# Two decoder layers: attention, retention, gated mixing, squared-ReLU MLP, RMS norm

A Trainium2 kernel in Tile, and a series of changes to it. Each change is traced through the code, then its result is given.

For each of two layers the kernel streams weight units from DRAM in the fixed order of `unit_order`, splits each into a high and a low part, and forms most products on TensorE from three matmuls accumulated in PSUM. VectorE and ScalarE evacuate the banks, while attention and retention run as background generators that `advance` steps between matmul groups. For the entries of `PARKED`, `raws_ahead` loads two raw weight chunks into tiles of tag `big`, and `sums_ahead` combines them and writes four parts to a DRAM tile in `park`, which `load_part` reads when that pair comes up. The hook `ahead` sums one loaded entry and loads the next. The scheduler orders engines by the reads and writes it traces on each tile, and tags with a fixed number of slots bound how many tiles live at once.

## The inputs

The reference program's inputs, by name, type and shape:

~~~text
x: float32 [1, 512, 1024]
g_mix: float32 [2, 1024]
w_in: float32 [2, 1024, 5888]
sinks: float32 [2, 8]
w_a: float32 [2, 512, 1024]
w_b: float32 [2, 1024, 1024]
w_out: float32 [2, 1024, 1024]
g_mlp: float32 [2, 1024]
w_up: float32 [2, 1024, 4096]
w_down: float32 [2, 4096, 1024]
g_final: float32 [1024]
~~~

## The kernel

This version passes the check below. Parts that the changes do not touch are left out, as marked.

~~~python
from contextlib import ExitStack
from functools import partial
import numpy as np
import concourse.bass as bass
import concourse.tile as tile
from concourse import mybir
from concourse._compat import with_exitstack
from concourse.masks import make_identity
F32 = mybir.dt.float32
F32R = mybir.dt.float32r
AF = mybir.ActivationFunctionType
ALU = mybir.AluOpType
AX = mybir.AxisListType
PSUM = bass.MemoryType.PSUM
P = 128
T = 512
D = 1024
KD = D // P
DEPTH = 2
NB = T // P
HEAD_DIM = 64
N_Q = 8
N_KV = 2
RET_HEADS = 4
RET_QK = 128
RET_V = 256
D_FF = 4096
EPS = 1e-6
MASKED = -3.0e38
O_Q = 0
O_K = O_Q + N_Q * HEAD_DIM
O_V = O_K + N_KV * HEAD_DIM
O_RQ = O_V + N_KV * HEAD_DIM
O_RK = O_RQ + RET_HEADS * RET_QK
O_RV = O_RK + RET_HEADS * RET_QK
O_RG = O_RV + RET_HEADS * RET_V
O_GA = O_RG + RET_HEADS * RET_V
O_GB = O_GA + D
N_IN = 46
UNIT = 1024
WARM = 10
PACE = 0.8
DEEP = 3
DELAY = 2
ASIDE = 48
FIRST_WIDE, LAST_WIDE = 6, 32
BETWEEN = (0, 2, 4, 5)
PARKED = (("w_b", 0), ("w_b", 2), ("w_out", 2), ("w_out", 4), ("w_out", 6))
H = T // 2
CROSSED = (0, 1, 4, 5, 2, 3, 6, 7)
def unit_order():
    def plain(name, *at):
        return [(name, i) for i in range(*at)]
    def pairs(src, *firsts):
        return [("pair", j, part, src) for j in firsts for part in range(4)]
    order = plain("w_in", 26) + plain("w_a", 4) + plain("w_in", 26, 46)
    order += pairs("w_b", 0, 2) + plain("w_b", 4, 8)
    order += plain("w_out", 2) + pairs("w_out", 2, 4, 6)
    for what, q, i in mlp_sequence():
        if what == "first":
            order += plain("w_up", 4)
        elif what == "pair":
            order += pairs("w_up", 8 * q + 2 * i)
        elif what == "down":
            order += plain("w_down", 8 * q + 2 * i, 8 * q + 2 * i + 2)
        else:
            order += plain("w_down", 8 * q, 8 * q + 8)
    return order
def mlp_sequence():
    seq = [("first", 0, 0), ("pair", 0, 2), ("pair", 0, 3)]
    for q in range(3):
        for i in range(4):
            seq += [("down", q, i), ("pair", q + 1, i)]
    return seq + [("last", 3, 0)]
def wide(chunk):
    return FIRST_WIDE <= chunk < LAST_WIDE
class Slots:
    def __init__(self, tiles):
        self.free = [[(t, i) for i in range(4)] for t in tiles]
    def one(self):
        part = [f for f in self.free if 0 < len(f) < 4]
        f = min(part, key=len) if part else next(f for f in self.free if f)
        return f.pop(0)
    def four(self):
        i = next(i for i, f in enumerate(self.free) if len(f) == 4)
        got, self.free[i] = self.free[i], []
        return got[0][0], got
    def give(self, *slots):
        for s in slots:
            own = [f for f in self.free if f and f[0][0] is s[0]]
            if own:
                own[0].append(s)
            else:
                next(f for f in self.free if not f).append(s)
def view(slot):
    return slot[0][:, slot[1], :]
@with_exitstack
def decoder(ctx, tc, xT, x_first, w_in, w_a, w_b, w_out, w_up, w_down, tables, decay, band, triangles, g_last, out):
    nc = tc.nc
    weights = {"w_in": w_in, "w_a": w_a, "w_b": w_b, "w_out": w_out, "w_up": w_up, "w_down": w_down}
    const = ctx.enter_context(tc.tile_pool(name="const", bufs=1))
    wpool = ctx.enter_context(tc.tile_pool(name="wpool", bufs=3))
    tmp = ctx.enter_context(tc.tile_pool(name="tmp", bufs=6))
    small = ctx.enter_context(tc.tile_pool(name="small", bufs=6))
    dram = ctx.enter_context(tc.tile_pool(name="dram", bufs=1, space=bass.MemoryType.DRAM))
    ps_mm = ctx.enter_context(tc.tile_pool(name="ps_mm", bufs=5, space=PSUM))
    ps_aux = ctx.enter_context(tc.tile_pool(name="ps_aux", bufs=3, space=PSUM))
    def f32(ap):
        return ap.bitcast(F32)
    def temp(name="t"):
        return tmp.tile([P, T], F32, tag="t", name=name)
    def big(name, dtype=F32):
        return tmp.tile([P, 2, T], dtype, tag="big", name=name, bufs=7)
    def bank(pool, name):
        return pool.tile([P, T], F32, tag=pool.name, name=name)
    n_gain, n_sink = 2 * DEPTH * KD, DEPTH * N_Q
    little_x = const.tile([P, P + KD * T], F32, name="x")
    gain = little_x[:, P - n_gain : P]
    sink = little_x[:, P - n_gain - n_sink : P - n_gain]
    eps, half, keep = (little_x[:, a : a + n] for a, n in ((0, 1), (8, N_KV), (16, P // 2)))
    keep = keep.bitcast(mybir.dt.uint8)
    x = little_x[:, P:].rearrange("p (k t) -> p k t", t=T)
    slots = Slots([const.tile([P, 4, T], F32R, name=f"r{i}") for i in range(14)])
    spill, aside = (dram.tile([P, KD, T], F32, name=n) for n in ("spill", "aside"))
    order = [(layer, *u) for layer in range(DEPTH) for u in unit_order()]
    raws, parts, homes = {}, {}, []
    state = {"next": 0, "loaded": 0, "split": 0}
    def halves(i):
        return (slice(0, UNIT // 2), slice(UNIT // 2, UNIT)) if i < 3 else (slice(0, UNIT),)
    last_low = []
    def raw_tile():
        return wpool.tile([P, UNIT], F32, tag="raw", name="raw")
    x_next = [1]
    def load_x():
        k = x_next[0]
        x_next[0] += 1
        nc.sync.dma_start(x[:, k, :], xT[:, k, :])
# ... lines 138 to 151 left out
    LEFT, RIGHT = slice(0, UNIT // 2), slice(UNIT // 2, UNIT)
    park = {at: dram.tile([P, 4, T], F32, name="park_%s_%d" % at) for at in PARKED}
    def is_parked(i):
        return order[i][1] == "pair" and (order[i][4], order[i][2]) in park
    def load_part(i):
# ... lines 157 to 170 left out
        elif part == 1:
            raws[i] = big("raw2").rearrange("p a t -> p (a t)")
            nc.sync.dma_start(raws[i][:, RIGHT], one[:, RIGHT])
    def raws_ahead(layer, src, j):
        two = [big("ahead").rearrange("p a t -> p (a t)") for _ in range(2)]
        for b, w in enumerate(two):
            nc.sync.dma_start(w, weights[src][layer, j + b])
        return two
    def sums_ahead(src, j, two):
        w1, w2 = two
        s1 = temp("ahead1")
        nc.vector.tensor_tensor(s1, w2[:, RIGHT], w2[:, LEFT], ALU.add)
        nc.vector.tensor_tensor(w2[:, RIGHT], w1[:, LEFT], w2[:, RIGHT], ALU.subtract)
        nc.vector.tensor_tensor(w1[:, LEFT], s1, w1[:, LEFT], ALU.subtract)
        nc.vector.tensor_tensor(w1[:, RIGHT], w1[:, RIGHT], w1[:, LEFT], ALU.subtract)
        for n, part in enumerate((s1, w1[:, LEFT], w2[:, RIGHT], w1[:, RIGHT])):
            nc.sync.dma_start(park[src, j][:, n, :], part)
# ... lines 188 to 200 left out
    def split_until(n):
        while state["split"] < min(n, len(order)):
# ... lines 203 to 211 left out
            else:
                first = (ASIDE, ASIDE) if paired else (0, 0)
                if paired and order[i][4] == "w_up" and wide(order[i][2]):
                    first = (ASIDE, 0)
                hi, lo = (
                    wpool.tile([P, UNIT + P], F32R, tag=n, name=n)[:, a : a + UNIT] for n, a in zip(("hi", "lo"), first)
                )
            for at in (LEFT,) if paired and order[i][3] == 3 else halves(i):
# ... lines 220 to 223 left out
                last_low[:] = [nc.vector.tensor_tensor(lo[:, at], raw[:, at], f32(hi[:, at]), ALU.subtract).ins]
            raws.pop(i - 3 if paired and not is_parked(i) else i, None)
            parts[i] = (hi, lo)
            state["split"] += 1
    def unit(name, layer):
        i = state["next"]
        assert order[i][:2] == (layer, name), (order[i], layer, name)
        state["next"] += 1
        split_until(i + 3)
        return parts.pop(i)
    nc.sync.dma_start(little_x[:, P - n_gain - n_sink : P + T], x_first)
    load_until(3)
    load_x()
    ones = const.tile([P, P], F32R, name="ones")
# ... lines 238 to 243 left out
    mask = const.tile([P, 2 * P], F32, name="mask")
    nc.sync.dma_start(mask, band)
    nc.sync.dma_start(keep, triangles)
    ident = const.tile([P, P], F32, name="ident")
# ... lines 248 to 253 left out
    def products(ps, pairs, start, stop, resume=False):
        n = len(pairs)
        for i, ((ah, al), (bh, bl)) in enumerate(pairs):
            more = {"skip_group_check": True} if resume else {}
            nc.tensor.matmul(ps, ah, bh, start=start and i == 0, stop=False, **more)
            nc.tensor.matmul(ps, ah, bl, start=False, stop=False, **more)
            nc.tensor.matmul(ps, al, bh, start=False, stop=stop and i == n - 1, **more)
# ... lines 261 to 268 left out
    def new_input():
        x_homes[:] = [slots.four() for _ in range(KD // 2)]
        xs[:] = [(x_homes[k // 2][0][:, k % 2, :], x_homes[k // 2][0][:, 2 + k % 2, :]) for k in range(KD)]
    def old_input():
        for t in x_homes:
            slots.give(*t[1])
    background = []
    credit = [0.0]
    def advance(rate=1.0):
        credit[0] += rate
        while credit[0] >= 1.0:
            credit[0] -= 1.0
            while background:
                try:
                    next(background[0])
                    break
                except StopIteration:
                    background.pop(0)
    def drain():
        while background:
            advance()
    def chunk(name, layer, moving, evacuate, rate=1.0):
        hi, lo = unit(name, layer)
        n = len(moving)
        ps = bank(ps_mm, "mm")
        pairs = [((hi[:, k * P : (k + 1) * P], lo[:, k * P : (k + 1) * P]), moving[k]) for k in range(n)]
        advance(rate)
        products(ps, pairs[: n // 2], True, False)
        advance(rate)
        products(ps, pairs[n // 2 :], False, True)
        evacuate(ps)
# ... lines 300 to 311 left out
    def all_of(steps):
        for step in steps:
            step()
# ... lines 315 to 332 left out
    def sum_parts(acc, folded=True):
        sh = tmp.tile([P, T], F32R, tag="sh", name="sh", bufs=1)
# ... lines 335 to 341 left out
        sl = tmp.tile([P, T], F32R, tag="sl", name="sl", bufs=1)
        split(sh, sl, acc)
        return [sh, sl]
    def inverse_rms_apart(both, n, dest):
# ... lines 346 to 353 left out
        row = dram.tile([NB, P], F32, tag="row", name="row", bufs=2)
# ... lines 355 to 375 left out
    def scaled_input(k, which):
        split(*xs[k], x[:, k, :], gain[:, which * KD + k : which * KD + k + 1])
    def squared_input(k, which):
        if k == 0:
            acc_of[which] = tmp.tile([P, T], F32, tag="acc", name="acc", bufs=1)
        square_sum(acc_of[which], x[:, k, :], k == 0)
    class Rms:
        def __init__(self, which, folded):
            self.which, self.folded = which, folded
        def prepare(self):
            self.parts = sum_parts(acc_of.pop(self.which), self.folded)
        def finish(self):
            self.value = tmp.tile([P, T], F32, tag="rstd", name="rstd", bufs=2)
            (inverse_rms if self.folded else inverse_rms_halved)(self.parts, D, self.value)
    def end(layer, uT):
# ... lines 391 to 396 left out
        sums = [small.tile([P, 8], F32, tag="st", name="st") for _ in range(NB)]
        def turned(f, b, at=slice(0, T)):
            pt = bank(ps_aux, "xT")[:, : at.stop - at.start]
            for i, c in enumerate(range(at.start // P, at.stop // P)):
                nc.tensor.transpose(pt[:, i * P : (i + 1) * P], x[:, 4 * f + c, b * P : (b + 1) * P], ident)
            return pt
        def multiply(ps, k, b, weights, start, stop, resume=False, at=slice(0, T)):
            hi, lo = weights
            cols, rows = slice((k % 2) * T + at.start, (k % 2) * T + at.stop), slice(b * P, (b + 1) * P)
            products(ps, [(tuple(m[:, rows] for m in uT[k]), (hi[:, cols], lo[:, cols]))], start, stop, resume)
# ... lines 407 to 416 left out
        H = T // 2
        steps = [(b, at) for b in range(NB) for at in ((slice(0, T),) if b < NB - 1 else (slice(0, H), slice(H, T)))]
        def seeded(b, at):
            ps = bank(ps_mm, "mm")[:, : at.stop - at.start]
            nc.scalar.activation(ps, turned(1, b, at), AF.Copy)
            return ps
        units = [unit("w_down", layer) for _ in range(4)]
        ahead = seeded(*steps[0])
        for b, ps in enumerate(banks):
            so_far = sums[b][:, 0:1]
# ... lines 427 to 430 left out
        for i, (b, at) in enumerate(steps):
            ps = ahead
            if i + 1 < len(steps):
                ahead = seeded(*steps[i + 1])
            for k in range(KD):
                multiply(ps, k, b, units[k // 2], False, False, True, at)
# ... lines 437 to 454 left out
    def layer_body(layer):
        g_mix, g_mlp = 2 * layer, 2 * layer + 1
        rms_mix, rms_mlp = Rms(g_mix, True), Rms(g_mlp, False)
        def rstd():
            return rms_mix.value
        def forms_home():
            t = slots.four()
            form = t[0].rearrange("p a (b t) -> p (a b) t", t=H).rearrange("p (j k s) t -> p j k s t", k=2, s=2)
            return t, form
# ... lines 464 to 467 left out
            def parts_of_forms(j):
                t = by_form[2 * (j // 2) + ks // 2]
                return [t[:, :, :, s, :] for s in range(2)]
# ... lines 471 to 483 left out
        def form_of(by_form):
            return lambda j: [by_form[2 * (j // 2) + k // 2][:, j % 2, k % 2, :, :] for k in range(4)]
        def block(half, tokens):
            at = slice(tokens * H, tokens * H + H)
            return [x_homes[k // 2][0][:, k % 2 :: 2, at] for k in range(4 * half, 4 * half + 4)]
        FIRST, SECOND = slice(0, H), slice(H, T)
        def narrow_pair(pool, step, form, block, put):
            def multiply(ps, weights, left, moving, start=True):
                hi, lo = weights
                cols = [slice((0 if left else 4 * P) + k * P, (0 if left else 4 * P) + (k + 1) * P) for k in range(4)]
                pairs = [((hi[:, c], lo[:, c]), m if isinstance(m, tuple) else (m[:, 0, :], m[:, 1, :])) for c, m in zip(cols, moving)]
                products(ps, pairs, start, True, not start)
# ... lines 496 to 522 left out
        def scaled_tables(i):
            raw, t = big("rawtab"), big("tab")
            nc.sync.dma_start(raw, tables[:, 2 * i : 2 * i + 2, :])
            nc.vector.tensor_tensor(t, raw, rstd().unsqueeze(1).broadcast_to([P, 2, T]), ALU.mult)
            return [t[:, j, :] for j in range(2)]
# ... lines 528 to 545 left out
        rcol = small.tile([P, NB], F32, tag="rcol", name="rcol", bufs=2)
        def stats():
            rms_mix.finish()
            attn_tabs.extend(scaled_tables(0))
        def squares():
            for k in range(KD):
                squared_input(k, g_mix)
        def stats_first():
            rms_mix.prepare()
            stats()
        def rstd_columns():
            for b in range(NB):
                own = temp("sm")[:, :P]
                nc.vector.tensor_tensor_reduce(
                    own, rstd()[:, b * P : (b + 1) * P], ident, 1.0, 0.0, ALU.mult, ALU.add, rcol[:, b : b + 1]
                )
        def beside(g, stack, src):
            for s in range(2):
                own, other = 64 * s + 32 * g, 64 * s + 32 - 32 * g
                nc.sync.dma_start(f32(stack)[other : other + 32, :], f32(src)[own : own + 32, :])
# ... lines 566 to 574 left out
        def put_v(ps):
# ... lines 576 to 578 left out
            nc.vector.tensor_tensor(r, r if layer == 0 else ps, rstd(), ALU.mult)
            v_box.append(r)
        def turn_v():
            r = v_box.pop()
            pt = bank(ps_aux, "vT")
            for b in range(NB):
# ... lines 585 to 617 left out
        def attention():
# ... lines 619 to 657 left out
            for n in range(NB):
# ... lines 659 to 661 left out
                for c in range(4):
# ... lines 663 to 681 left out
                    s3 = sm[:, : 2 * w].rearrange("p (g k) -> p g k", g=2)
                    st = small.tile([P, 8], F32, tag="st", name="st")
                    nm, es, su, rc = (st[:, 2 * i : 2 * i + 2] for i in range(4))
                    for g in range(N_KV):
                        nc.vector.tensor_tensor_reduce(
                            s3[:, g, :],
                            ps[:, 2 * g * P : 2 * g * P + w],
                            low[:, g, :] if n == 0 else mask,
                            -(HEAD_DIM**-0.5),
                            sink[:, col + g : col + g + 1],
                            ALU.add,
                            ALU.min,
                            nm[:, g : g + 1],
                        )
                    nc.vector.tensor_tensor(es, nm, sink[:, col : col + 2], ALU.subtract)
                    for g in range(N_KV):
                        nc.scalar.activation(
                            s3[:, g, :], s3[:, g, :], AF.Exp, bias=nm[:, g : g + 1], scale=-1.0, accum_out=su[:, g : g + 1]
                        )
                    last_exp[:] = [nc.scalar.activation(es, es, AF.Exp).ins]
                    nc.vector.tensor_tensor(rc, su, es, ALU.add)
                    nc.vector.reciprocal(rc, rc)
                    if n > 0:
                        nc.vector.tensor_tensor(s3[:, :, :P], s3[:, :, :P], s3[:, :, P:], ALU.add)
                    factors = rc.unsqueeze(2).broadcast_to([P, N_KV, P])
                    nc.vector.tensor_tensor(s3[:, :, :P], s3[:, :, :P], factors, ALU.mult)
                    if ready and c == 1 + DELAY:
                        weighted(ready.pop())
                    if c % 2 == 1:
                        pend.append((n, c - 1, two))
                    if c % 2 == 1 and len(pend) > 1:
                        done = pend.pop(0)
                        transposed(*done)
                        if done[1] == 2:
                            ready.append(done[0])
                    yield
            while pend:
                transposed(*pend.pop(0))
                yield
            weighted(NB - 1)
            for t in q_t + p_t:
                slots.give(*t[1])
            slots.give(*k_s, *v_s)
        last_exp = []
        background.append(attention())
        def gate(dest):
            def put(ps):
                nc.vector.tensor_tensor(dest, ps, rstd(), ALU.mult)
                nc.scalar.activation(dest, dest, AF.Sigmoid)
            return put
        mixed = [x[:, c, :] for c in range(KD)]
        def put_gate(c):
            def put(ps):
                nc.vector.tensor_tensor(mixed[c], ps, rstd(), ALU.mult)
            return put
        for c in range(KD):
            chunk("w_in", layer, xs, put_gate(c), PACE)
        rq, rk = {}, {}
        ret_tabs = []
        def put_ret(box, h):
            def put(ps):
                if not ret_tabs:
                    ret_tabs.extend(scaled_tables(1))
                hi, lo = slots.one(), slots.one()
                split(view(hi), view(lo), rotate(ps, ret_tabs))
                box[h] = (hi, lo)
            return put
        def qk(h, rate=1.0, between=lambda: None):
            chunk("w_in", layer, xs, put_ret(rk, h), rate)
            between()
            chunk("w_in", layer, xs, put_ret(rq, h), rate)
        rv = {}
        def values(pair, between=lambda: None):
            banks = [bank(ps_mm, "rv") for _ in range(NB)]
            for u in range(4):
                hi, lo = unit("w_in", layer)
                for j in range(2):
                    k = 2 * u + j
                    cols = slice(j * T, (j + 1) * T)
                    for b, ps in enumerate(banks):
                        at = slice(b * P, (b + 1) * P)
                        products(
                            ps, [(tuple(m[:, at] for m in xs[k]), (hi[:, cols], lo[:, cols]))], k == 0, k == KD - 1
                        )
                    advance()
                if u % 2 == 0:
                    between()
            for b, ps in enumerate(banks):
                hi, lo = slots.one(), slots.one()
                split(view(hi), view(lo), ps, rcol[:, b : b + 1])
                rv[pair, b] = (hi, lo)
        rg, rg_next, rg_tiles = {}, {}, {}
        def put_rg(i):
            def put(ps):
                if i % 2 == 0:
                    two = rg_tiles[i // 2] = big("z")
                    rg[i], rg_next[i + 1] = two[:, 0, :], two[:, 1, :]
                else:
                    rg[i] = rg_next.pop(i)
                nc.vector.tensor_tensor(rg[i], ps, rstd(), ALU.mult)
                if i >= 4:
                    silu(i)
            return put
        def silu(i):
            s = temp("sig")
            nc.scalar.activation(s, rg[i], AF.Sigmoid)
            nc.vector.tensor_tensor(rg[i], rg[i], s, ALU.mult)
        ret = {}
        def at(both, part, j):
            if j == NB - 1:
                return view(both[0][2])[:, T // 2 + part * P : T // 2 + (part + 1) * P]
            return view(both[part][j])[:, : T - j * P]
        class Head:
            def __init__(self, h):
                self.h = h
            def scores(self, js):
                h = self.h
                if js[0] == 0:
                    self.dm = tmp.tile([P, T], F32, tag="acc", name="dm", bufs=1)
                    nc.sync.dma_start(self.dm, decay[:, h, :])
                    self.s = [[slots.one() for _ in range(3)] for _ in range(2)]
                (qh_, ql_), (kh_, kl_) = ([view(s) for s in box[h]] for box in (rq, rk))
                for j in js:
                    n = T - j * P
                    ps = bank(ps_aux, "ret")
                    rows = slice(j * P, (j + 1) * P)
                    s = temp("s")
                    (tile_h, at_h), (tile_l, at_l) = rq[h]
                    if j == NB - 1 and tile_h is tile_l and at_l > at_h:
                        both = tile_h[:, at_h : at_l + 1 : at_l - at_h, j * P :]
                        nc.tensor.matmul(ps[:, : 2 * P], kh_[:, rows], both, start=True, stop=True)
                        nc.tensor.matmul(
                            ps[:, :P], kl_[:, rows], qh_[:, j * P :], start=False, stop=True, skip_group_check=True
                        )
                        nc.scalar.activation(s[:, :P], ps[:, P : 2 * P], AF.Copy)
                        nc.vector.tensor_tensor(s[:, :P], s[:, :P], ps[:, :P], ALU.add)
                        nc.vector.tensor_tensor(s[:, :P], s[:, :P], self.dm[:, :P], ALU.mult)
                    else:
                        pairs = [((kh_[:, rows], kl_[:, rows]), (qh_[:, j * P :], ql_[:, j * P :]))]
                        products(ps[:, :n], pairs, True, True)
                        nc.vector.tensor_tensor(s[:, :n], ps[:, :n], self.dm[:, :n], ALU.mult)
                    split(at(self.s, 0, j), at(self.s, 1, j), s[:, :n])
                if js[-1] == NB - 1:
                    slots.give(*rq.pop(h), *rk.pop(h))
                    self.rr, self.sq = [], []
            def outputs(self, e):
                h = self.h
                ps = bank(ps_aux, "r")
                cols = slice((h % 2) * RET_V + e * P, (h % 2) * RET_V + (e + 1) * P)
                for j in range(NB):
                    vhi, vlo = (view(s) for s in rv[h // 2, j])
                    parts = [at(self.s, part, j) for part in range(2)]
                    if j < NB - 1:
                        products(ps[:, j * P :], [((vhi[:, cols], vlo[:, cols]), parts)], j == 0, j == NB - 2)
                last = bank(ps_aux, "last")
                both = view(self.s[0][2])[:, T // 2 :]
                nc.tensor.matmul(last[:, : 2 * P], vhi[:, cols], both, start=True, stop=True)
                nc.tensor.matmul(last[:, :P], vlo[:, cols], both[:, :P], start=False, stop=True, skip_group_check=True)
                if e == 0:
                    self.both = big("rr")
                r = self.both[:, e, :]
                nc.scalar.activation(r, ps, AF.Copy)
                for a in range(2):
                    nc.vector.tensor_tensor(r[:, T - P :], r[:, T - P :], last[:, a * P : (a + 1) * P], ALU.add)
                q = temp("sq")
                nc.scalar.activation(q, r, AF.Square)
                self.rr.append(r)
                self.sq.append(q)
                if e == 1:
                    slots.give(*self.s[0], *self.s[1])
                    if h % 2:
                        for j in range(NB):
                            slots.give(*rv.pop((h // 2, j)))
                    nc.vector.tensor_tensor(q, self.sq[0], q, ALU.add)
                    self.parts = sum_parts(q)
            def norm(self):
                self.inv = temp("inv")
                (inverse_rms if self.h == 3 else inverse_rms_apart)(self.parts, RET_V, self.inv)
            def finish(self):
                h = self.h
                for e in range(2):
                    z = rg.pop(2 * h + e)
                    nc.vector.tensor_tensor(z, z, self.inv, ALU.mult)
                    nc.vector.tensor_tensor(z, self.rr[e], z, ALU.mult)
                    hi, lo = slots.one(), slots.one()
                    split(view(hi), view(lo), z)
                    ret[2 * h + e] = (hi, lo)
        def retention(pair):
            two = [Head(2 * pair), Head(2 * pair + 1)]
            for head in two:
                for js in ((0, 1), (2, 3)):
                    head.scores(js)
                    yield
            two[0].outputs(0)
            yield
            two[0].outputs(1)
            yield
            two[1].outputs(0)
            yield
            yield
            two[0].norm()
            yield
            two[1].outputs(1)
            yield
            yield
            yield
            two[1].norm()
            yield
            yield
            while 4 * pair + 3 not in rg:
                yield
            for head in two:
                head.finish()
                yield
            for i in (pair, pair + 2):
                homes_r[i] = forms_home()
                by_form_r[i] = homes_r[i][1]
            sum_input(by_form_r, [rg_tiles[2 * pair], rg_tiles[2 * pair + 1]], 2 * pair)
        homes_r, by_form_r = [None] * 4, [None] * 4
        qk(0, PACE)
        for i in range(4):
            chunk("w_in", layer, xs, put_rg(i), PACE)
        drain()
        rstd_columns()
        with tc.issue_after(last_exp[0]):
            for hs in (slice(0, T // 2), slice(T // 2, T)):
                nc.scalar.activation(x[:, :, hs], x[:, :, hs], AF.Sigmoid)
            for i in range(4):
                silu(i)
        to_load, to_sum = [(layer, *at) for at in PARKED], []
        def load_ahead():
            if to_load:
                to_sum.append((*to_load[0][1:], raws_ahead(*to_load.pop(0))))
        def ahead():
            if to_sum:
                with tc.issue_after(last_low[0]):
                    sums_ahead(*to_sum.pop(0))
            load_ahead()
        load_ahead()
        load_ahead()
        qk(1)
        values(0, ahead)
        aT = [(a_h[:, c, :], a_l[:, c, :]) for c in range(4)]
        for u in range(4):
            hi, lo = unit("w_a", layer)
            for j in range(2):
                c = 2 * u + j
                ps = bank(ps_mm, "mm")
                pairs = []
                for k in range(4):
                    cols = slice(k * 256 + j * P, k * 256 + (j + 1) * P)
                    pairs.append(((hi[:, cols], lo[:, cols]), aT[k]))
                products(ps, pairs, True, True)
                nc.vector.tensor_tensor(mixed[c], mixed[c], ps, ALU.mult)
            if u % 2 == 0:
                ahead()
        for t in a_t:
            slots.give(*t[1])
        background.append(retention(0))
        qk(2, between=ahead)
        qk(3)
        values(1)
        drain()
        background.append(retention(1))
        for i in range(4, 8):
            chunk("w_in", layer, xs, put_rg(i), 1.25)
        gates, gate_tiles, fresh = [], [], []
        def put_aside(c):
            def put(ps):
                if c % 2 == 0:
                    fresh[:] = [big("gb")]
                gate(fresh[0][:, c % 2, :])(ps)
                if c % 2:
                    nc.sync.dma_start(aside[:, c - 1 : c + 1, :], fresh[0])
            return put
        for c in range(KD):
            chunk("w_in", layer, xs, put_aside(c), 1.25)
        drain()
        old_input()
        def gate_tile():
            c = len(gates)
            two = big("gate")
            nc.sync.dma_start(two, aside[:, c : c + 2, :])
            gate_tiles.append(two)
            gates.extend(two[:, j, :] for j in range(2))
        ms = {}
        def split_mixed(c, m):
            hi, lo = slots.one(), slots.one()
            split(view(hi), view(lo), m)
            ms[CROSSED[c]] = (hi, lo)
        def put_mixed(c):
            def put(ps):
                m = gates[c]
                nc.vector.tensor_tensor(m, ps, m, ALU.mult)
                nc.vector.tensor_tensor(m, m, mixed[CROSSED[c]], ALU.add)
                split_mixed(c, m)
            return put
        rT = [tuple(view(s) for s in ret[k]) for k in range(KD)]
        delayed = []
        def delayed_step():
            turn = iter(range(6))
            def step(ins):
                now = next(turn)
                if now in (2, 4) and delayed:
                    with tc.issue_after(ins):
                        delayed.pop(0)()
            return step
        def mixed_pair(c):
            gate_tile()
            two, own = gate_tiles[c // 2], CROSSED[c]
            def put(i, at, src, z):
                return nc.vector.tensor_tensor(two[:, i, at], two[:, i, at], src, ALU.mult)
            narrow_pair(ps_aux if c == 0 else ps_mm, delayed_step(), form_of(by_form_r), block_r, put)
            nc.vector.tensor_tensor(two, two, x[:, own : own + 2, :], ALU.add)
            delayed.extend(partial(split_mixed, c + i, gates[c + i]) for i in range(2))
        def block_r(half, tokens):
            at = slice(tokens * H, tokens * H + H)
            return [tuple(m[:, at] for m in rT[CROSSED[k]]) for k in range(4 * half, 4 * half + 4)]
        for c in (0, 2):
            mixed_pair(c)
        all_of(delayed)
        delayed.clear()
        for t, _ in homes_r:
            slots.give(*t[1])
        homes_m = [forms_home(), None, forms_home(), None]
        by_form_m = [h and h[1] for h in homes_m]
        sum_input(by_form_m, gate_tiles[:2], 0)
        for c in range(4, KD):
            if c % 2 == 0:
                gate_tile()
            chunk("w_b", layer, rT, put_mixed(c))
        for k in range(KD):
            slots.give(*ret.pop(k))
        homes_m[1::2] = [forms_home() for _ in range(2)]
        by_form_m[:] = [h[1] for h in homes_m]
        sum_input(by_form_m, gate_tiles[2:], 2)
        source = xT if layer == 0 else spill
        for c in range(KD):
            nc.sync.dma_start(x[:, c, :], source[:, c, :])
        new_input()
        def next_input(c):
            scaled_input(c, g_mlp)
            squared_input(c, g_mlp)
        def put_x(c):
            def put(ps):
                nc.vector.tensor_tensor(x[:, c, :], x[:, c, :], ps, ALU.add)
                delayed.append(partial(next_input, c))
            return put
        def add_to_x(c):
            def put(i, at, src, z):
                own = x[:, c + i, at] if isinstance(i, int) else x[:, c : c + 2, at]
                return nc.vector.tensor_tensor(own, own, src, ALU.add)
            return put
        mT = [tuple(view(s) for s in ms[k]) for k in range(KD)]
        def block_m(half, tokens):
            at = slice(tokens * H, tokens * H + H)
            return [tuple(m[:, at] for m in mT[k]) for k in range(4 * half, 4 * half + 4)]
        two_chunks("w_out", layer, [mT[k] for k in CROSSED], [put_x(c) for c in range(2)])
        for c in range(2, KD, 2):
            pool = ps_mm if c == 4 else ps_aux
# ... lines 1042 to 1044 left out
        for k in range(KD):
            slots.give(*ms.pop(k))
        for t, _ in homes_m:
            slots.give(*t[1])
        def positive(i, at, src, z):
            factor = rms_mlp.value[:, at]
            if not isinstance(i, int):
                factor = factor.unsqueeze(1).broadcast_to([P, 2, H])
            return nc.vector.scalar_tensor_tensor(z[:, i, at], src, 0.0, factor, ALU.max, ALU.mult)
# ... lines 1054 to 1058 left out
        def put_up(ps):
# ... lines 1060 to 1063 left out
            split(view(hi), view(lo), t)
            up[0].append((view(hi), view(lo)))
            up_slots[0].extend((hi, lo))
        def up_home():
            if any(len(f) == 4 for f in slots.free):
                t, own = slots.four()
                return t[:, 0:2, :], t[:, 2:4, :], own
            return big("uhi", F32R), big("ulo", F32R), []
# ... lines 1072 to 1080 left out
            def join(dest, ps):
                side = temp("side")[:, :H]
                nc.scalar.activation(side, ps[:, H:], AF.Copy)
                nc.vector.tensor_tensor(dest, ps[:, :H], side, ALU.add)
            def join_copied(dest, ps, u):
                nc.vector.tensor_tensor(u[:, :H], u[:, :H], u[:, H:], ALU.add)
                nc.vector.tensor_tensor(u[:, :H], u[:, :H], ps[:, H:], ALU.add)
                nc.vector.tensor_tensor(dest, ps[:, :H], u[:, :H], ALU.add)
# ... lines 1089 to 1122 left out
        def pair(q, i, late):
# ... lines 1124 to 1126 left out
            def step(ins):
                now = next(turn)
                while late and now == BETWEEN[4 - len(late)]:
                    with tc.issue_after(ins), tc.issue_after(last_low[0]):
                        late.pop(0)()
            z = wide_pair(c == FIRST_WIDE + 2, i == 0 and q > 1, pool, step) if wide(c) else narrow_pair(pool, step, form, block, positive)
            all_of(late)
            late.clear()
            hi, lo, own = up_home()
            for i in range(2):
                nc.scalar.activation(z[:, i, :], z[:, i, :], AF.Square)
                split(hi[:, i, :], lo[:, i, :], z[:, i, :])
                up[q].append((hi[:, i, :], lo[:, i, :]))
            up_slots[q].extend(own)
        def put_down(c, last=False):
# ... lines 1142 to 1148 left out
        def first_hooks():
            def at1():
                rms_mlp.finish()
                sum_input(by_form, scaled_pair(2, g_mlp), 2)
            return {0: lambda: (rms_mlp.prepare(), sum_input(by_form, scaled_pair(0, g_mlp), 0)), 1: at1}
        for what, q, i in mlp_sequence():
            if what == "first":
                late = group("w_up", layer, xs, [put_up] * 4, first_hooks())
            elif what == "pair":
                pair(q, i, late)
# ... lines 1159 to 1185 left out
def _by_chunk(w, cols):
    return w[:, cols].reshape(-1, P, len(cols)).transpose(1, 0, 2)
def _units_group(w, cols):
    t = _by_chunk(w, cols)
    return [t[:, 2 * u : 2 * u + 2].reshape(P, UNIT) for u in range(4)]
def _units_twos(w):
    units = []
    for i in range(0, w.shape[1], 2 * P):
        t = _by_chunk(w, np.arange(i, i + 2 * P))
        units += [t[:, 4 * u : 4 * u + 4].reshape(P, UNIT) for u in range(2)]
    return units
def _units_chunks(w, cols):
    n = UNIT // (w.shape[0] // P)
    return [_by_chunk(w, cols[i : i + n]).reshape(P, UNIT) for i in range(0, len(cols), n)]
def _w_in_units(w):
# ... lines 1201 to 1207 left out
    def pairs(o, h):
        return np.concatenate([o + h * RET_QK + 2 * r(64) + s for s in range(2)])
    def qk(h):
        return _units_chunks(w, pairs(O_RK, h)) + _units_chunks(w, pairs(O_RQ, h))
    units = _units_group(w, np.concatenate([head_k, head_v, heads_q[0], heads_q[1]]))
    units += _units_chunks(w, heads_q[2]) + _units_chunks(w, heads_q[3])
    units += _units_chunks(w, O_GA + r(D))
    units += qk(0)
    units += _units_chunks(w, O_RG + r(T))
    units += qk(1)
    units += _units_group(w, O_RV + r(T))
    units += qk(2) + qk(3)
    units += _units_group(w, O_RV + T + r(T))
    units += _units_chunks(w, O_RG + T + r(T))
    units += _units_chunks(w, O_GB + _crossed(r(D)))
    return units
def _crossed(cols):
    return cols.reshape(KD, P)[list(CROSSED)].reshape(-1)
def _swapped(u):
    return np.concatenate([u[:, UNIT // 2 :], u[:, : UNIT // 2]], 1)
def _out_units(w):
    r = np.arange
    units = _units_twos(w[_crossed(r(D))][:, : 2 * P])
    return units + [_swapped(u) if i % 2 else u for i, u in enumerate(_units_chunks(w, 2 * P + r(D - 2 * P)))]
def _ret_units(w):
    cols = _crossed(np.arange(D))
    paired = _units_chunks(w[cols], cols[:T])
    return [_swapped(u) if i % 2 else u for i, u in enumerate(paired)] + _units_chunks(w, cols[T:])
def _up_units(w):
    units = _units_group(w, np.arange(T))
    for i, u in enumerate(_units_chunks(w, np.arange(T, D_FF))):
        units.append(np.concatenate([u[:, UNIT // 2 :], u[:, : UNIT // 2]], 1) if i % 2 else u)
    return units
def _down_units(w, last):
# ... lines 1242 to 1251 left out
def _half_grouped(w):
    r = np.arange
    return _units_group(w, r(T)) + _units_chunks(w, T + r(T))
def _stack(w, of):
    return np.ascontiguousarray(np.stack([np.stack(of(m)) for m in w]))
def _tables():
# ... lines 1258 to 1260 left out
    ang = pos[None, :] * np.tile(inv, 4)[:, None]
    sign = np.where(np.arange(P) < 64, f(-1), f(1))[:, None]
    steps = np.append(np.arange(63, dtype=f) * (f(1) / f(63)), f(1))
    theta = f(1.0) / np.power(10000.0, steps.astype(np.float64)).astype(f)
    ang_r = pos[None, :] * np.tile(theta, 2)[:, None]
# ... lines 1266 to 1274 left out
    return rotary, decay, band, triangles
def _laid_out(x, g_mix, w_in, sinks, w_a, w_b, w_out, g_mlp, w_up, w_down, g_final):
    r = np.arange
    wa_rows = np.concatenate([(4 * g + c) * HEAD_DIM + r(HEAD_DIM) for c in range(4) for g in range(2)])
# ... lines 1279 to 1284 left out
    return {
# ... lines 1286 to 1288 left out
        "w_a": _stack(w_a, lambda w: _units_chunks(w[wa_rows], r(D))),
        "w_b": _stack(w_b, _ret_units),
        "w_out": _stack(w_out, _out_units),
        "w_up": _stack(w_up, _up_units),
        "w_down": np.ascontiguousarray(np.stack([np.stack(_down_units(m, l == DEPTH - 1)) for l, m in enumerate(w_down)])),
        "tables": rotary,
# ... lines 1295 to 1299 left out
def kernel(**inputs):
# ... lines 1301 to 1304 left out
    args = {
        n: nc.dram_tensor(f"{n}_in", a.shape, mybir.dt.from_np(a.dtype), kind="ExternalInput").ap()
        for n, a in arrays.items()
    }
    out = nc.dram_tensor("y_out", (T, D), F32, kind="ExternalOutput").ap()
# ... lines 1310 to 1315 left out
~~~

## The check

Each version is built for the chip and then run in the instruction-level simulator with its race detector on. The run must end, and the outputs must be finite and agree with the reference within bounds. A version can fail by a data race (a PSUM bank conflict among them), a semaphore race, a deadlock, NaN or inf, wrong values, a read of memory that it has not written, or a refusal by the build. The simulator fills memory that was never written with NaN and refuses most reads of bytes that still belong to an earlier tile. Tile gives a tile its slot at its first write; tiles of one tag take their slots in the order in which the code first writes them, while other ready work may be reordered; a deadlock over slots is found when the kernel is built.

## Change 1, to the kernel above

~~~diff
--- before.py
+++ after.py
@@ -45,7 +45,7 @@
 ASIDE = 48
 FIRST_WIDE, LAST_WIDE = 6, 32
 BETWEEN = (0, 2, 4, 5)
-PARKED = (("w_b", 0), ("w_b", 2), ("w_out", 2), ("w_out", 4), ("w_out", 6))
+PARKED = (("w_b", 0), ("w_b", 2), ("w_out", 6), ("w_up", 4), ("w_up", 6))
 H = T // 2
 CROSSED = (0, 1, 4, 5, 2, 3, 6, 7)
 def unit_order():
@@ -764,7 +764,7 @@
                             ps, [(tuple(m[:, at] for m in xs[k]), (hi[:, cols], lo[:, cols]))], k == 0, k == KD - 1
                         )
                     advance()
-                if u % 2 == 0:
+                if u == 0:
                     between()
             for b, ps in enumerate(banks):
                 hi, lo = slots.one(), slots.one()
@@ -901,6 +901,12 @@
         qk(0, PACE)
         for i in range(4):
             chunk("w_in", layer, xs, put_rg(i), PACE)
+        to_load, to_sum = [(layer, *at) for at in PARKED], []
+        def load_ahead():
+            if to_load:
+                to_sum.append((*to_load[0][1:], raws_ahead(*to_load.pop(0))))
+        load_ahead()
+        load_ahead()
         drain()
         rstd_columns()
         with tc.issue_after(last_exp[0]):
@@ -917,9 +923,7 @@
                 with tc.issue_after(last_low[0]):
                     sums_ahead(*to_sum.pop(0))
             load_ahead()
-        load_ahead()
-        load_ahead()
-        qk(1)
+        qk(1, between=ahead)
         values(0, ahead)
         aT = [(a_h[:, c, :], a_l[:, c, :]) for c in range(4)]
         for u in range(4):
@@ -933,12 +937,12 @@
                     pairs.append(((hi[:, cols], lo[:, cols]), aT[k]))
                 products(ps, pairs, True, True)
                 nc.vector.tensor_tensor(mixed[c], mixed[c], ps, ALU.mult)
-            if u % 2 == 0:
+            if u != 2:
                 ahead()
         for t in a_t:
             slots.give(*t[1])
         background.append(retention(0))
-        qk(2, between=ahead)
+        qk(2)
         qk(3)
         values(1)
         drain()
~~~

The change replaces two PARKED entries, moves the first two load_ahead calls ahead of drain() beside an added definition of to_load, to_sum and load_ahead, keeping the later one, and redistributes the ahead calls. Two things are to be checked: whether every park tile is written by sums_ahead before load_part reads it, and whether the seven big slots admit the earlier raws_ahead tiles.

A park tile is written by `nc.sync.dma_start(park[src, j][:, n, :], part)` in `sums_ahead`, which only `ahead` calls, one entry per call and only under `if to_sum:`. The early block loads `("w_b", 0)` and `("w_b", 2)` and appends both to `to_sum`. The kept line `to_load, to_sum = [(layer, *at) for at in PARKED], []` stands in the same function and rebinds both names. At the first `ahead`, `to_load` therefore has five entries again and `to_sum` has none.

The hook runs five times: in `qk(1, between=ahead)`, in `values(0, ahead)` at `u == 0`, and in the `w_a` loop at u = 0, 1 and 3. The first call only loads entry 1. Calls two to five sum entries 1 to 4 and load entries 2 to 5. `("w_up", 6)` is loaded last and never summed, yet `is_parked` is true for it, so `load_part` reads a park tile that nothing wrote.

The slots are not what breaks: the four early `ahead` tiles have no reader, so only their own DMAs delay their release.

Verdict: it produces NaN or inf.

Result: the version produced NaN or inf.

~~~text
NonfiniteError: park_w_up_6_96 has 65536 nan elements, 100%
~~~

## Change 2, to the kernel above

~~~diff
--- before.py
+++ after.py
@@ -764,7 +764,7 @@
                             ps, [(tuple(m[:, at] for m in xs[k]), (hi[:, cols], lo[:, cols]))], k == 0, k == KD - 1
                         )
                     advance()
-                if u % 2 == 0:
+                if u == 0:
                     between()
             for b, ps in enumerate(banks):
                 hi, lo = slots.one(), slots.one()
~~~

The change makes values call its between hook only after unit 0, instead of after units 0 and 2. Two things are to be checked: whether the remaining ahead calls run sums_ahead for all five PARKED entries before load_part reads their park tiles, and whether the big tiles from raws_ahead are released in time for the later tiles of that tag.

`sums_ahead` fills one park tile per `ahead` call. The two `load_ahead` calls before `qk(1)` put entries 1 and 2 into `to_sum`, so each following `ahead` call sums one entry and loads one more while any is left. With `if u == 0:` the call `values(0, ahead)` runs the hook once. The `w_a` loop runs it at u = 0 and 2, and `qk(2, between=ahead)` runs it once. `values(1)` has the default hook, which does nothing.

That makes four calls for five entries. They sum `("w_b", 0)`, `("w_b", 2)`, `("w_out", 2)` and `("w_out", 4)`. The third call loads `("w_out", 6)`, which stays in `to_sum` after the fourth. `is_parked` still finds that pair in `park`, so `load_part` reads its DRAM tile with no write before it, and that read meets the simulator's NaN fill.

The `big` tiles cause no trouble of their own. Four pairs are read by `sums_ahead`, and the fifth pair has only its load as an access, so its release waits for no reader.

Verdict: it produces NaN or inf.

Result: the version produced NaN or inf.

~~~text
NonfiniteError: park_w_out_6_96 has 65536 nan elements, 100%
~~~

## Change 3, to the kernel above

~~~diff
--- before.py
+++ after.py
@@ -917,9 +917,7 @@
                 with tc.issue_after(last_low[0]):
                     sums_ahead(*to_sum.pop(0))
             load_ahead()
-        load_ahead()
-        load_ahead()
-        qk(1)
+        qk(1, between=ahead)
         values(0, ahead)
         aT = [(a_h[:, c, :], a_l[:, c, :]) for c in range(4)]
         for u in range(4):
~~~

The change removes the two load_ahead calls before qk(1) and passes ahead to qk(1) as its between hook. Two things are to be checked: whether the ahead calls, starting with to_sum empty, load and sum all five PARKED entries before load_part reads them, and whether the big and t slots let each sums_ahead follow its raws_ahead without a circular wait.

`ahead` sums an entry only `if to_sum:` and then calls `load_ahead`. Its calls are one in `qk(1, between=ahead)`, two in `values(0, ahead)` at u = 0 and 2, two in the `w_a` loop, and one in `qk(2, between=ahead)`: six in all. The first finds `to_sum` empty and loads entry 1. Call k, for k = 2 to 5, sums entry k-1 and loads entry k. Call six sums `("w_out", 6)`. At that hook the units 27 to 45 of `w_in` still stand before the `w_b` pairs in `unit_order`, so all five park writes are traced ahead of the parked units.

After each call at most one loaded pair awaits its sum. Two `ahead` tiles, the `tab` tile of `ret_tabs` and two `z` tiles make five of seven `big` slots. The first `rr` tile comes with the fifth step of `retention(0)`, in `qk(3)`, after the last sum. `sums_ahead` reads only its two loaded tiles and its own `ahead1`, and `scores`, whose `s` tiles precede the last `ahead1` in tag `t`, reads no `big` tile, so no wait leads back.

Verdict: it passes the check.

Result: the version passed the check.

## Change 4, to the kernel above

~~~diff
--- before.py
+++ after.py
@@ -45,7 +45,7 @@
 ASIDE = 48
 FIRST_WIDE, LAST_WIDE = 6, 32
 BETWEEN = (0, 2, 4, 5)
-PARKED = (("w_b", 0), ("w_b", 2), ("w_out", 2), ("w_out", 4), ("w_out", 6))
+PARKED = (("w_b", 0), ("w_b", 2), ("w_out", 2), ("w_out", 4), ("w_out", 6), ("w_up", 4), ("w_up", 6))
 H = T // 2
 CROSSED = (0, 1, 4, 5, 2, 3, 6, 7)
 def unit_order():
@@ -939,7 +939,7 @@
             slots.give(*t[1])
         background.append(retention(0))
         qk(2, between=ahead)
-        qk(3)
+        qk(3, between=ahead)
         values(1)
         drain()
         background.append(retention(1))
~~~

The change adds w_up pairs 4 and 6 to PARKED and passes ahead to qk(3) as its between hook. Two things are to be checked: whether the ahead calls run sums_ahead for all seven entries before load_part reads their park tiles, and whether the seven big slots hold the raws_ahead tiles beside the rr tiles of Head.outputs without a circular wait.

The two `load_ahead` calls before `qk(1)` load entries 1 and 2. After that each `ahead` call sums one entry and loads one while any is left. The calls are two in `values(0, ahead)`, two in the `w_a` loop, one in `qk(2, between=ahead)` and one in `qk(3, between=ahead)`: six. `values(1)` passes no hook. Calls one to five load entries 3 to 7, and the six calls sum entries 1 to 6. `("w_up", 6)` is the seventh: it sits in `to_sum` and no call follows. Nothing writes its park tile, while `is_parked` sends that pair to it, so `load_part` reads unwritten DRAM.

After the hook of `qk(2)`, four `ahead` tiles, `tab` and two `z` tiles count seven `big` slots, just before `two[0].outputs(0)` wants one for `rr`. The pair of `("w_up", 6)` has no reader, however, so it is released once its loads have landed. That gives `rr` its slot without waiting for the sum in `qk(3)`. The build therefore gets past the slots, and the missing sum is the fault that is met.

Verdict: it produces NaN or inf.

Result: the version produced NaN or inf.

~~~text
NonfiniteError: park_w_up_6_98 has 65536 nan elements, 100%
~~~

## Change 5, to the kernel above

~~~diff
--- before.py
+++ after.py
@@ -45,7 +45,7 @@
 ASIDE = 48
 FIRST_WIDE, LAST_WIDE = 6, 32
 BETWEEN = (0, 2, 4, 5)
-PARKED = (("w_b", 0), ("w_b", 2), ("w_out", 2), ("w_out", 4), ("w_out", 6))
+PARKED = (("w_b", 0), ("w_b", 2), ("w_out", 6), ("w_up", 4), ("w_up", 6))
 H = T // 2
 CROSSED = (0, 1, 4, 5, 2, 3, 6, 7)
 def unit_order():
@@ -764,7 +764,7 @@
                             ps, [(tuple(m[:, at] for m in xs[k]), (hi[:, cols], lo[:, cols]))], k == 0, k == KD - 1
                         )
                     advance()
-                if u % 2 == 0:
+                if u == 0:
                     between()
             for b, ps in enumerate(banks):
                 hi, lo = slots.one(), slots.one()
@@ -901,6 +901,12 @@
         qk(0, PACE)
         for i in range(4):
             chunk("w_in", layer, xs, put_rg(i), PACE)
+        to_load, to_sum = [(layer, *at) for at in PARKED], []
+        def load_ahead():
+            if to_load:
+                to_sum.append((*to_load[0][1:], raws_ahead(*to_load.pop(0))))
+        load_ahead()
+        load_ahead()
         drain()
         rstd_columns()
         with tc.issue_after(last_exp[0]):
@@ -908,18 +914,12 @@
                 nc.scalar.activation(x[:, :, hs], x[:, :, hs], AF.Sigmoid)
             for i in range(4):
                 silu(i)
-        to_load, to_sum = [(layer, *at) for at in PARKED], []
-        def load_ahead():
-            if to_load:
-                to_sum.append((*to_load[0][1:], raws_ahead(*to_load.pop(0))))
         def ahead():
             if to_sum:
                 with tc.issue_after(last_low[0]):
                     sums_ahead(*to_sum.pop(0))
             load_ahead()
-        load_ahead()
-        load_ahead()
-        qk(1)
+        qk(1, between=ahead)
         values(0, ahead)
         aT = [(a_h[:, c, :], a_l[:, c, :]) for c in range(4)]
         for u in range(4):
@@ -933,12 +933,12 @@
                     pairs.append(((hi[:, cols], lo[:, cols]), aT[k]))
                 products(ps, pairs, True, True)
                 nc.vector.tensor_tensor(mixed[c], mixed[c], ps, ALU.mult)
-            if u % 2 == 0:
+            if u != 2:
                 ahead()
         for t in a_t:
             slots.give(*t[1])
         background.append(retention(0))
-        qk(2, between=ahead)
+        qk(2)
         qk(3)
         values(1)
         drain()
~~~

The change replaces two PARKED entries, moves to_load, to_sum, load_ahead and its first two calls ahead of drain(), and redistributes the ahead calls over qk(1), values(0) and the w_a loop. Two things are to be checked: whether the seven big slots admit the raws_ahead tiles at that earlier point, and whether sums_ahead fills all five park tiles before load_part reads them.

At the moved `load_ahead` calls, the `big` tiles whose printed readers are still to come are `tab` of `ret_tabs`, filled in `qk(0, PACE)`, and the two `z` tiles made by `put_rg` for i = 0 and 2. Two `raws_ahead` calls add four tiles, and 3 + 4 = 7 fits the tag's `bufs=7`. Later each `ahead` sums a pair before it loads another, so at most two pairs wait for their sums at any time.

The lists and `load_ahead` are now defined once, so the entries loaded early stay in `to_sum`. The hook runs in `qk(1, between=ahead)`, once in `values(0, ahead)` at `u == 0`, and in the `w_a` loop at u = 0, 1 and 3. Call k sums entry k, and calls one to three load entries 3 to 5, so five calls write five park tiles. All stand before `background.append(retention(0))`, hence before any `rr` tile of the layer is traced. In `unit_order` the `w_in` units 26 to 45 still come between these calls and the first parked pair, so every park write is traced before its read. `_up_units` swaps the halves of the second unit of each pair as `_out_units` does, so the new entries take the same sums.

Verdict: it passes the check.

Result: the version passed the check.

## Change 6, to the kernel above

~~~diff
--- before.py
+++ after.py
@@ -45,7 +45,7 @@
 ASIDE = 48
 FIRST_WIDE, LAST_WIDE = 6, 32
 BETWEEN = (0, 2, 4, 5)
-PARKED = (("w_b", 0), ("w_b", 2), ("w_out", 2), ("w_out", 4), ("w_out", 6))
+PARKED = (("w_b", 0), ("w_b", 2), ("w_out", 2), ("w_out", 4), ("w_out", 6), ("w_up", 4))
 H = T // 2
 CROSSED = (0, 1, 4, 5, 2, 3, 6, 7)
 def unit_order():
@@ -939,8 +939,8 @@
             slots.give(*t[1])
         background.append(retention(0))
         qk(2, between=ahead)
-        qk(3)
-        values(1)
+        qk(3, between=ahead)
+        values(1, ahead)
         drain()
         background.append(retention(1))
         for i in range(4, 8):
~~~

The change adds w_up pair 4 to PARKED and passes ahead to qk(3) and values(1) as their between hook. Two things are to be checked: whether the seven big slots hold the sixth entry's raws_ahead tiles beside the rr tiles of retention(0) without a circular wait, and whether sums_ahead fills all six park tiles before load_part reads them.

Two `load_ahead` calls and the first four `ahead` calls (two in `values(0, ahead)`, two in the `w_a` loop) load all six entries and sum four. The hook of `qk(2)` sums the fifth and loads nothing. `chunk` advances the background twice, so `qk(2)` spends four steps on `scores`, and `two[0].outputs(0)` runs in the first chunk of `qk(3)`. By then one pair, `("w_up", 4)`, holds two `big` slots, with `tab` and two `z` tiles beside it: five. The `rr` tile of head 0 is the sixth and that of head 1 the seventh. Neither waits for the last sum, so both `sq` tiles of head 0 are written and `ahead1` can follow them in tag `t`.

The hook of `qk(3)` is the sixth call and sums `("w_up", 4)`. The two calls in `values(1, ahead)` find both lists empty. `_up_units` swaps the halves of the second unit of each pair as `_out_units` does, so `sums_ahead` forms the same combination. The `w_up` pairs come after `w_b` and `w_out` in `unit_order`, well behind this write.

Verdict: it passes the check.

Result: the version passed the check.

## Change 7, on top of change 6

~~~diff
--- before.py
+++ after.py
@@ -45,7 +45,7 @@
 ASIDE = 48
 FIRST_WIDE, LAST_WIDE = 6, 32
 BETWEEN = (0, 2, 4, 5)
-PARKED = (("w_b", 0), ("w_b", 2), ("w_out", 2), ("w_out", 4), ("w_out", 6), ("w_up", 4))
+PARKED = (("w_b", 0), ("w_b", 2), ("w_out", 2), ("w_out", 4), ("w_out", 6), ("w_up", 4), ("w_up", 6))
 H = T // 2
 CROSSED = (0, 1, 4, 5, 2, 3, 6, 7)
 def unit_order():
~~~

The change adds w_up pair 6 to PARKED as a seventh entry and leaves the ahead calls where they are. Two things are to be checked: whether the rr tiles of Head.outputs can get big slots without waiting on a sums_ahead whose ahead1 must follow sq in tag t, and whether the ahead calls sum all seven entries before load_part reads them.

Two `load_ahead` calls and five `ahead` calls, the fifth in `qk(2)`, load seven entries and sum five. `("w_up", 4)` and `("w_up", 6)` then hold four `big` slots, `tab` of `ret_tabs` one and the two `z` tiles two: 4 + 3 = 7. `qk(2)` advances `retention(0)` through its four `scores` steps, so the first chunk of `qk(3)` runs `two[0].outputs(0)`, whose `nc.scalar.activation(r, ps, AF.Copy)` needs a slot for `rr`.

`("w_up", 4)` is summed by the hook of `qk(3)`, traced after `outputs(0)` and `outputs(1)`. Its `ahead1` has tag `t`, where `sq`, computed from `r`, comes first. Thus `rr` waits for that pair, the pair for `ahead1`, `ahead1` for the first write of `sq`, and `sq` for `rr`. The other pair is summed later still, in `values(1, ahead)`. The `z` tiles wait for `finish`, which reads `rr`, and the last `rotate(ps, ret_tabs)` on `tab` is traced behind the stuck sum.

By count the eight `ahead` calls cover seven sums, but the slots form a closed circle first.

Verdict: it deadlocks.

Result: the version deadlocked.

~~~text
DeadlockException: Deadlock detected!
Tile dm_2396 (needed by I-2397, InstDMACopy from kernel.py::801) is waiting for a slot of tag 'acc' of pool 'tmp' (bufs=1); all of that tag's slots are held by dm_2325.
Tile rr_1970 (needed by I-1971, InstActivation from kernel.py::843) is waiting for a slot of tag 'big' of pool 'tmp' (bufs=7); all of that tag's slots are held by ahead_1749, ahead_1750, ahead_1871, ahead_1872, tab_1090, z_1241, z_1323.
Tile last_1998 (needed by I-1999, InstMatmult from kernel.py::838) is waiting for a slot of tag 'ps_aux' of pool 'ps_aux' (bufs=3); all of that tag's slots are held by last_1967, r_1957, r_1988.
[cut]
~~~
